# A change to a kernel

A Trainium2 kernel in raw Bass. Each change is traced through the code before it is run; then its result is given, and at the end why.

## The inputs

From the reference program:

~~~python
D_MODEL = 1024
BATCH = 1
SEQ = 256
DEPTH = 2
N_MIXERS = 2
N_HEADS = 16
HEAD_DIM = D_MODEL // N_HEADS
BLOCK_Q = 128
POOL_WINDOWS = (2, 4, 8, 16)
N_POOL_GROUPS = len(POOL_WINDOWS)
POOL_GROUP = D_MODEL // N_POOL_GROUPS
D_FF = 2816
PLE_DIM = 256
EPS = 1e-6
CHUNK = 64
Q_BLOCK = 128
ROPE_THETA = 10000.0
LN_EPS = 1e-5
RMS_EPS = 1e-6
DN_ALPHA = (2 * DEPTH) ** 0.25
DN_BETA = (8 * DEPTH) ** -0.25
N_MLA = (DEPTH + 1) // 2
N_DSA = DEPTH // 2
MLA_HEADS = 8
MLA_NOPE = 128
MLA_ROPE = 64
MLA_V = 128
MLA_Q_RANK = 384
MLA_KV_RANK = 256
MLA_IN = MLA_Q_RANK + MLA_KV_RANK + MLA_ROPE
DSA_HEADS = 8
DSA_HEAD_DIM = D_MODEL // DSA_HEADS
IDX_HEADS = 8
IDX_DIM = 64
DSA_TOPK_MAX = 256
DSA_HD = DSA_HEADS * DSA_HEAD_DIM
DSA_IN = 3 * DSA_HD + IDX_HEADS * IDX_DIM + IDX_DIM + IDX_HEADS
PEER_HEADS = 8
PEER_NKEYS = 128
PEER_EXPERTS = PEER_NKEYS * PEER_NKEYS
PEER_QDIM = 256
PEER_TOPK = 16
PEER_TOK_BLOCK = 128
_drawn_inputs = setup_inputs
def setup_inputs(seed=0):
    out = dict(first_inputs(seed))
    for name, value in second_inputs(seed + 1).items():
        if name != "x":
            out[name + "_2"] = value
    return out
def setup_inputs(seed=0):
    import zlib
    import numpy as np
    out = dict(_drawn_inputs(seed))
    spreads = {}
    factors = {'q_norm': 3.008,
     'k_norm': 3.19,
     'norm_ple': 3.528,
     'mla_q_norm_2': 8.0,
     'mla_kv_norm_2': 8.0}
    for name, (base, spread) in spreads.items():
        noise = np.random.default_rng([zlib.crc32(name.encode()), seed]).standard_normal(out[name].shape)
        drawn = base * np.exp(spread * noise) if base else spread * noise
        out[name] = __import__('jax').numpy.asarray(drawn.astype(out[name].dtype))
    for name, factor in factors.items():
        out[name] = (out[name] * factor).astype(out[name].dtype)
    return out
~~~

## The kernel

This version passes the check below. Parts that the changes do not touch are left out, as marked.

~~~python
import numpy as np
from contextlib import ExitStack, contextmanager
import concourse.bass as bass
from concourse import mybir
F32 = mybir.dt.float32
F32R = mybir.dt.float32r
U32 = mybir.dt.uint32
ALU = mybir.AluOpType
ACT = mybir.ActivationFunctionType
AX_X = mybir.AxisListType.X
P = 128
D = 1024
T = 256
TB = T // P
HALVES = 2
PARTS = TB * HALVES
KD = D // P
# ... lines 18 to 28 left out
NK = 128
K16 = 16
UNIT = 1024
RAW, SPLIT = 6, 4
# ... lines 33 to 39 left out
IDENT, IOTA, HALF, ONE, QG, KG, G_MLA = 0, 128, 256, 257, 258, 259, 260
G_NORM = 265
# ... lines 42 to 49 left out
A_XN, A_SQ = 28672, 30720
# ... lines 51 to 79 left out
    at = 0
    for part, count in unit_plan():
# ... lines 82 to 92 left out
    for at in FFN_AT:
# ... lines 94 to 99 left out
PER_FFN = sum(RELAY_PLAN)
# ... lines 101 to 114 left out
    at = 0
# ... lines 116 to 133 left out
class Tally:
    def __init__(self, eng, start=()):
        self.eng, self.at, self.step, self.i = eng, dict(start), {}, None
    def value(self, sem):
        v = self.at.get(sem.name, 0)
        return v if self.i is None else v + self.step.get(sem.name, 0) * self.i
    def after(self, sem, n=1):
        self.at[sem.name] = self.at.get(sem.name, 0) + n
        return self.value(sem)
    skip = after
    @contextmanager
    def loop(self, turns, steps):
        base = dict(self.at)
        self.step = {s.name: n for s, n in steps}
        with self.eng.Fori(0, turns) as i:
            self.i = i
            yield i
        for name in set(self.at) | set(self.step):
            grew = self.at.get(name, 0) - base.get(name, 0)
            assert grew == self.step.get(name, 0), (name, grew, self.step.get(name, 0))
            self.at[name] = base.get(name, 0) + grew * turns
        self.i, self.step = None, {}
def program(nc, stream, x_in_dram, consts, stickc, poolc, scalec, ropec, lnc, subkeys, out):
    with ExitStack() as ctx:
# ... lines 158 to 168 left out
        act_hi, act_lo = act_both[:, 0], act_both[:, 1]
# ... lines 170 to 175 left out
        def sem(name):
            return ctx.enter_context(nc.semaphore(name))
# ... lines 178 to 180 left out
        small = sb("small", [P, 96])
# ... lines 182 to 186 left out
        ps = ctx.enter_context(nc.psum_tensor("ps", [P, 8, 512], F32))
# ... lines 188 to 191 left out
        x_in = [sem(f"x_in{b}") for b in range(TB)]
        consts_in, stick_in, pool_in, rope_in, ln_in, subkeys_in = (
# ... lines 194 to 199 stand in the diff
        stat_ready = sem("stat_ready")
        mean_ready = sem("mean_ready")
        part_done = sem("part_done")
        var_ready = sem("var_ready")
        rstd_ready = sem("rstd_ready")
        scale_ready = sem("scale_ready")
        rows_ready = sem("rows_ready")
# ... lines 207 to 212 left out
        sum_ready = sem("sum_ready")
        silu_done = sem("silu_done")
        h_ready = sem("h_ready")
# ... lines 216 to 265 left out
        ident = cst[:, IDENT:IDENT + P]
        iota = cst[:, IOTA:IOTA + P]
        def area(at, n):
            return arena[:, at:at + n]
        def tok(at, n):
            return area(at, TB * n).rearrange("p (b n) -> p b n", b=TB)
        def blk(at, n, w=T):
            return area(at, n * w).rearrange("p (k t) -> p k t", k=n)
        def acc(s, n=D):
            return ps[:, 4 * s:4 * s + 4, :].rearrange("p (b h) c -> p b (h c)", b=TB)[:, :, 0:n]
        sq = tok(A_SQ, D)
        xT = blk(A_XN, KD)
# ... lines 278 to 283 stand in the diff
        keep = arena[:, :].rearrange("p (c t) -> p c t", t=T)
        stay, logw = blk(A_STAY, HEADS, PAIR), blk(A_LOGW, HEADS, PAIR)
# ... lines 286 to 289 left out
        neg_tri, neg_ones = area(A_TERMS, P), area(A_TERMS + P, P)
        neg_mask = area(A_TERMS + 2 * P, P)
# ... lines 292 to 311 left out
        gate_cells = nc.dram_tensor("gate_cells", [NK * NK * T, 1], F32)
        token = sb("token", [P, TB])
        cell, experts = hot[:, 0, :].bitcast(U32), hot[:, 1, :]
        both_rows = nc.dram_tensor("both_rows", [NK * NK, 2 * D], F32)
# ... lines 316 to 318 left out
        def half(h):
            return slice(D // HALVES * h, D // HALVES * h + D // HALVES)
# ... lines 321 to 327 left out
        def _(sp):
            for b in range(TB):
                sp.dma_start(x[:, b, :], x_in_dram[P * b:P * b + P, :]).then_inc(x_in[b], 16)
# ... lines 331 to 359 left out
            sp.wait_ge(x_ready, PARTS * 4 * DEPTH + TB * 2 * DEPTH)
# ... lines 361 to 363 left out
        def _(pool):
            t = Tally(pool)
            pool.wait_ge(consts_in, 16)
            def power(src, dst, n, ready=rstd_ready):
                pool.wait_ge(var_ready, t.after(var_ready))
                pool.tensor_tensor(small[:, dst:dst + n], small[:, src:src + n],
                                   cst[:, HALF:HALF + 1].broadcast_to([P, n]), ALU.pow).then_inc(ready, 1)
            def norm(ready=rstd_ready):
                for b in range(TB):
                    power(b, 16 + b, 1, ready)
            def x_changed(n=PARTS):
                pool.wait_ge(x_ready, t.after(x_ready, n))
            def relay(f):
                first = f * PER_FFN
                def load(n):
                    s = (first + n) % RELAY_IN
                    if n >= RELAY_IN:
                        pool.wait_ge(relay_turned, first + n - RELAY_IN + 1)
# ... lines 382 to 385 left out
                for n in range(PER_FFN):
                    s = (first + n) % RELAY_OUT
                    pool.wait_ge(relay_turned, first + n + 1)
                    for a in range(4):
                        rows = both_rows[P * (first + n):P * (first + n) + P, T * a:T * a + T]
# ... lines 391 to 413 left out
            def load_gates(copies):
                rows = gate_cells.rearrange("(c i t) o -> c i (t o)", c=NK, i=NK)
                for b in range(TB):
                    pool.wait_ge(scattered[b], 16 * PICKS // TB)
                for c in range(NK):
                    if c >= GATE_RING:
                        pool.wait_ge(weighted, c - GATE_RING + 1)
                    pool.dma_start(hot[:, c % GATE_RING, :], rows[c]).then_inc(gates_in[c % GATE_RING], 16)
# ... lines 422 to 442 left out
            for i in range(DEPTH):
# ... lines 444 to 448 left out
                if i == 0:
                    pool.dma_start(area(A_STICKC, STICK_COLS), stickc).then_inc(stick_in, 16)
                else:
                    pool.dma_start(area(A_POOLC, 2048), poolc).then_inc(pool_in, 16)
                    pool.dma_start(area(A_SCALE, D), scalec).then_inc(pool_in, 16)
# ... lines 454 to 464 left out
            for i in range(DEPTH):
                at = M_ROPE if i == 0 else S_ROPE
                pool.dma_start(area(at, ROPE_COLS), ropec).then_inc(rope_in, 16)
# ... lines 468 to 475 left out
                pool.dma_start(area(E_SK, 2048), subkeys[i]).then_inc(subkeys_in, 16)
# ... lines 477 to 489 left out
        def _(act):
# ... lines 491 to 495 left out
            def split(n=1):
                for _ in range(n):
                    u = units[0]
                    units[0] += 1
                    act.wait_ge(landed[u % RAW], t.after(landed[u % RAW], 16))
                    free = t.after(unit_used)
                    if u >= SPLIT:
                        act.wait_ge(unit_used, free)
# ... lines 504 to 521 stand in the diff
                    else:
                        for k in (2 * b, 2 * b + 1):
                            ins = act.activation(act_hi[:, k, :], ps[:, 4 + b, (k % 2) * T:(k % 2) * T + T],
                                                 ACT.Copy, scale=cst[:, gain + k:gain + k + 1])
                    ins.then_inc(turned_hi, 1)
            def turned_ln(n):
                for b in range(4):
                    act.wait_ge(turned, t.after(turned))
                    for k in (2 * b, 2 * b + 1):
# ... lines 531 to 534 left out
                    act.activation(act_hi[:, 2 * b:2 * b + 2, :], xT[:, 2 * b:2 * b + 2, :],
                                   ACT.Copy).then_inc(turned_hi, 1)
# ... lines 537 to 544 left out
            def keep_turned(dst, banks, gain=1.0):
                for n, b in enumerate(banks):
                    act.wait_ge(turned, t.after(turned))
                    act.activation(dst[:, 512 * n:512 * n + 512], ps[:, b, :], ACT.Copy,
                                   scale=gain).then_inc(turned_kept, 1)
            def product_done():
                act.wait_ge(unit_used, t.value(unit_used))
            def keep_acc(dst, s, n=D, func=ACT.Copy, roots=0):
# ... lines 553 to 555 left out
                for b in range(TB):
                    scale = small[:, 16 + b:17 + b] if roots else 1.0
                    ins = act.activation(dst[:, b, :], acc(s, n)[:, b, :], func, scale=scale)
                ins.then_inc(acc_kept, 1)
# ... lines 560 to 591 stand in the diff
                def weights_of(p):
                    act.wait_ge(c_done, p + 1)
                    act.activation(logw[:, 2 * p:2 * p + 2, :], logit(p), ACT.Exp).then_inc(w_exp, 1)
                def output_high(p):
                    act.wait_ge(o_done, t.after(o_done))
                    act.activation(act_hi[:, p, :].rearrange("p (b q) -> p b q", b=TB), mixed(p),
                                   ACT.Copy).then_inc(o_hi, 1)
# ... lines 599 to 615 left out
            def heads_high(k, bank):
                act.wait_ge(o_done, t.after(o_done))
                act.activation(act_hi[:, k, :], ps[:, bank, 0:T], ACT.Copy).then_inc(o_hi, 1)
            def attention(sm_at, pt_at):
                sm, pT = blk(sm_at, H2, PAIR), blk(pt_at, H2, PAIR)
                for n in range(H2 + 2):
                    if n < H2:
                        act.wait_ge(max_ready, t.after(max_ready))
                        for b, (lo, hi) in enumerate(((0, P), (P, PAIR))):
                            ins = act.activation(sm[:, n, lo:hi], sm[:, n, lo:hi], ACT.Exp,
                                                 bias=stats[:, 2 * n + b:2 * n + b + 1],
                                                 accum_out=stats[:, 16 + 2 * n + b:17 + 2 * n + b])
                        ins.then_inc(e_done, 1)
                    if 1 <= n <= H2:
                        act.wait_ge(p_turned, t.after(p_turned))
                        act.activation(pT[:, n - 1, :], ps[:, 4 + (n - 1) % 2, 0:PAIR], ACT.Copy).then_inc(p_kept, 1)
                    if n >= 2:
                        heads_high(n - 2, 6 + n % 2)
            def layer_norm():
                for b in range(TB):
                    act.wait_ge(mean_ready, t.after(mean_ready))
                    act.activation(sq[:, b, :], x[:, b, :], ACT.Square,
                                   bias=small[:, 12 + b:13 + b],
                                   accum_out=small[:, 4 + b:5 + b]).then_inc(stat_ready, 1)
            def exp_gates(n, at):
                act.wait_ge(best_ready, t.after(best_ready))
                e = gates[:, at:at + K16]
                act.activation(e, e, ACT.Exp, bias=stats[:, n:n + 1],
                               accum_out=stats[:, 16 + n:17 + n]).then_inc(gates_exp, 1)
            def keep_query(u, used):
                act.wait_ge(unit_used, used + u + 1)
                act.activation(area(E_Q + T * u, T), ps[:, 4 + u % 2, 0:T], ACT.Copy).then_inc(query_kept, 1)
            def keep_scores(h):
                act.wait_ge(scores_done, t.after(scores_done))
                act.activation(area(E_S + 512 * h, 512), ps[:, 6 + h % 2, :], ACT.Copy).then_inc(score_kept, 1)
            def gathered():
# ... lines 652 to 684 left out
                for g in range(PAIRED_GROUPS, len(GROUPS)):
                    gelu(g)
                    if g == PAIRED_GROUPS:
# ... lines 688 to 694 stand in the diff
                    split(KD)
                    relayed(2 * i)
# ... lines 697 to 699 left out
                    keep_turned(area(A_QT, 2048), range(4), cst[:, QG:QG + 1])
                    split(KEY_TURN + 1)
                    keep_turned(area(A_KT, 2048), range(4), cst[:, KG:KG + 1])
# ... lines 703 to 707 left out
                else:
                    split(KD)
# ... lines 710 to 716 stand in the diff
                split(KD)
                relayed(2 * i + 1)
                product_done()
                act.wait_ge(scale_ready, TB * (2 * i + 2))
                for b in range(TB):
                    act.activation(sigma[:, b, :], acc(0)[:, b, :], ACT.Sigmoid,
                                   scale=small[:, 16 + b:17 + b]).then_inc(sigma_ready, 1)
            t.skip(x_ready, PARTS)
            for i in range(DEPTH):
                if i == 0:
                    turned_high()
# ... lines 728 to 730 left out
                if i == 0:
# ... lines 732 to 738 left out
                    for c, (lo, hi) in enumerate(((0, Q_RANK), (Q_RANK, Q_RANK + KV_RANK))):
                        for b in range(TB):
                            ins = act.activation(sq[:, b, lo:hi], c_tok[:, b, lo:hi], ACT.Square,
                                                 accum_out=small[:, 8 + 2 * c + b:9 + 2 * c + b])
                    ins.then_inc(stat_ready, 1)
# ... lines 744 to 770 left out
                else:
# ... lines 772 to 784 left out
                    act.activation(area(S_KIT, T), ps[:, 2, 0:T], ACT.Copy).then_inc(turned_kept, 1)
# ... lines 786 to 833 left out
                def chunk_high(c):
                    act.wait_ge(weighted, c + 1)
                    act.activation(act_hi[:, c % RING, :], keep[:, c, :], ACT.Copy).then_inc(eh_hi, 1)
# ... lines 837 to 845 left out
        def _(dve):
# ... lines 847 to 852 left out
            def split(n=1):
                for _ in range(n):
                    u = units[0]
                    units[0] += 1
                    dve.wait_ge(hi_done, t.after(hi_done))
                    dve.tensor_tensor(w_lo[:, u % RAW, :], raw[:, u % RAW, :],
                                      w_hi[:, u % SPLIT, :].bitcast(F32), ALU.subtract).then_inc(lo_done, 1)
            def product_done(pending=0):
                dve.wait_ge(unit_used, t.at[hi_done.name] + pending - SPLIT)
            def inverse_root(b, squares, eps):
                dve.tensor_scalar(small[:, b:b + 1], squares, 1.0 / D, eps, ALU.mult,
                                  ALU.add).then_inc(var_ready, 1)
                dve.wait_ge(rstd_ready, t.after(rstd_ready))
            def turned_low(gain=None):
                for b in range(4):
                    dve.wait_ge(turned_hi, t.after(turned_hi))
                    if gain is None:
                        ins = dve.tensor_tensor(act_lo[:, 2 * b:2 * b + 2, :].rearrange("p k t -> p (k t)"),
                                                ps[:, 4 + b, :],
                                                act_hi[:, 2 * b:2 * b + 2, :].rearrange("p k t -> p (k t)").bitcast(F32),
                                                ALU.subtract)
                    else:
                        for k in (2 * b, 2 * b + 1):
                            ins = low_with_gain(k, ps[:, 4 + b, (k % 2) * T:(k % 2) * T + T], gain)
                    ins.then_inc(act_ready, 1)
            def low_with_gain(k, src, gain):
                return dve.scalar_tensor_tensor(act_lo[:, k, :], src, cst[:, gain + k:gain + k + 1],
                                                act_hi[:, k, :].bitcast(F32), ALU.mult, ALU.subtract)
            def turned_ln():
                for b in range(4):
                    dve.wait_ge(turned_hi, t.after(turned_hi))
                    dve.tensor_tensor(act_lo[:, 2 * b:2 * b + 2, :], xT[:, 2 * b:2 * b + 2, :],
                                      act_hi[:, 2 * b:2 * b + 2, :].bitcast(F32), ALU.subtract).then_inc(act_ready, 1)
            def variance(b):
                dve.wait_ge(stat_ready, t.after(stat_ready, HALVES))
                at = 8 + HALVES * b
# ... lines 889 to 918 stand in the diff
                def relay(n):
                    dve.wait_ge(relay_in[n % RELAY_IN], 16 * (n // RELAY_IN + 1))
                    if n >= RELAY_OUT:
                        dve.wait_ge(relay_out[n % RELAY_OUT], 64 * (n // RELAY_OUT))
                    dve.transpose(area(A_RELAY_OUT + UNIT * (n % RELAY_OUT), UNIT)
                                  .rearrange("p (c k s) -> p c k s", c=4, k=KD),
                                  area(A_RELAY_IN + UNIT * (n % RELAY_IN), UNIT)
                                  .rearrange("p (k c r) -> p c k r", k=KD, c=4)).then_inc(relay_turned, 1)
                def relays(c):
# ... lines 928 to 938 stand in the diff
                    dve.tensor_tensor(prod[:, s, :], silu[:, s, :], gate_up_sum[:, s, T:2 * T],
                                      ALU.mult).then_inc(h_ready, 1)
                    if not last:
                        split()
                    dve.wait_ge(h_hi_ready, t.after(h_hi_ready))
# ... lines 944 to 958 stand in the diff
                flat = rows.rearrange("p b n -> p (b n)")
                sqf = sq.rearrange("p b n -> p (b n)")
                step(dve.tensor_tensor(sqf, flat, flat, ALU.mult))
                split()
                step(dve.tensor_reduce(small[:, 32:64], sqf.rearrange("p (h d) -> p h d", d=HD), AX_X, ALU.add))
                dve.tensor_scalar(small[:, 32:64], small[:, 32:64], scale, eps, ALU.mult,
                                  ALU.add).then_inc(var_ready, 1)
                split(4)
                dve.wait_ge(rstd_ready, t.after(rstd_ready))
                heads = flat.rearrange("p (h d) -> p h d", d=HD)
                dve.tensor_tensor(heads, heads, small[:, 64:96].unsqueeze(2).broadcast_to([P, 32, HD]),
                                  ALU.mult).then_inc(rows_ready, 1)
# ... lines 971 to 975 left out
            def stick_terms():
# ... lines 977 to 980 left out
                dve.tensor_scalar(neg_ones, area(A_STICKC + PAIR + P, P), -1.0, None, ALU.mult).then_inc(terms_ready, 1)
# ... lines 982 to 1055 left out
            def residual(b, h, c):
                step(dve.scalar_tensor_tensor(x[:, b, c], x[:, b, c], ALPHA, acc(0)[:, b, c], ALU.mult, ALU.add,
                                              accum_out=small[:, 8 + HALVES * b + h:9 + HALVES * b + h]))
            def mean(b):
                at = 8 + HALVES * b
                step(dve.tensor_tensor(small[:, at:at + 1], small[:, at:at + 1], small[:, at + 1:at + 2], ALU.add))
                dve.tensor_scalar(small[:, 12 + b:13 + b], small[:, at:at + 1], -1.0 / D, None,
                                  ALU.mult).then_inc(mean_ready, 1)
            def layer_norm(rows=False, pending=1):
# ... lines 1065 to 1071 stand in the diff
                dve.wait_ge(mean_ready, t.after(mean_ready, TB))
                for b in range(TB):
                    dve.wait_ge(stat_ready, t.after(stat_ready))
                    inverse_root(b, small[:, 4 + b:5 + b], LN_EPS)
                    for h in range(HALVES):
                        dve.tensor_scalar(x[:, b, half(h)], x[:, b, half(h)], small[:, 12 + b:13 + b],
                                          small[:, 16 + b:17 + b], ALU.add, ALU.mult).then_inc(rows_ready, 1)
            def finish_block(b, loaded, value):
                dve.wait_ge(loaded, value)
                xb = x[:, b, :]
                step(dve.tensor_tensor(xb, xb, ln_g, ALU.mult))
                dve.tensor_tensor(xb, xb, ln_b, ALU.add).then_inc(x_ready, 1)
            def finish_x():
                t.after(ln_in, 16)
                for b in range(TB):
                    finish_block(b, ln_in, t.value(ln_in))
# ... lines 1088 to 1094 stand in the diff
                    split(KD)
                    stick_terms()
                    head_norm(q_tok, 1.0, HD * EPS)
                    head_norm(k_tok, 1.0 / HD, EPS)
                    t.skip(acc_kept)
                    stick_breaking()
                    split(KD - 1)
                    for n in range(PARTS):
                        b, c = part(n, 1)
                        dve.tensor_tensor(x[:, b, c], acc(0)[:, b, c], x[:, b, c], ALU.add).then_inc(x_ready, 1)
                else:
                    split(KD)
                    t.skip(acc_kept)
                    turned_low()
                    dve.wait_ge(pool_in, t.after(pool_in, 32))
                    for n in range(PARTS):
# ... lines 1111 to 1122 stand in the diff
                    dve.tensor_tensor(x[:, b, c], sq[:, b, c], x[:, b, c], ALU.add).then_inc(x_ready, 1)
            for i in range(DEPTH):
                if i == 0:
                    turned_low()
# ... lines 1127 to 1131 left out
                if i == 0:
# ... lines 1133 to 1142 left out
                    dve.wait_ge(stat_ready, t.after(stat_ready))
# ... lines 1144 to 1146 left out
                    dve.wait_ge(rstd_ready, t.after(rstd_ready))
# ... lines 1148 to 1151 left out
                    ins.then_inc(rows_ready, 1)
# ... lines 1153 to 1159 left out
                    rope(heads_of(M_ROT, H2, ROPE), heads_of(M_QR, H2, ROPE), heads_of(M_RA, H2, ROPE),
                         heads_of(M_RB, H2, ROPE), tables, 32).then_inc(rows_ready, 1)
# ... lines 1162 to 1166 left out
                else:
# ... lines 1168 to 1179 left out
                    dve.tensor_copy(kid[:, :, IDX:P], kid[:, :, 0:IDX]).then_inc(rows_ready, 1)
                    split(KD)
                    dve.wait_ge(acc_kept, t.after(acc_kept))
                    rope(heads_of(S_QROT, H2, P), heads_of(A_Q, H2, P), heads_of(S_RA, H2, P),
                         heads_of(S_RB, H2, P), wide, 64).then_inc(rows_ready, 1)
# ... lines 1185 to 1206 left out
                    rope(heads_of(S_KROT, H2, P), heads_of(A_K, H2, P), heads_of(S_RA, H2, P),
                         heads_of(S_RB, H2, P), wide, 64).then_inc(rows_ready, 1)
# ... lines 1209 to 1287 left out
                def decode(n):
# ... lines 1289 to 1291 left out
                    for f in range(2):
                        half = eq[:, K16 * f:K16 * f + K16, :]
# ... lines 1294 to 1310 left out
                def merge(n, half):
                    mine, h, b = picks_of(n), n // TB, n % TB
                    first = slice(column(b), column(b) + K16 * h)
# ... lines 1314 to 1340 left out
                def rows_gathered():
# ... lines 1342 to 1346 left out
                    def dot(p, b):
                        dve.wait_ge(row_in[p % ROW_RING], 16 * (p // ROW_RING + 1))
                        dve.scalar_tensor_tensor(
                            row[:, p % ROW_RING, 0:D], row[:, p % ROW_RING, 0:D], 1.0, x_rows[:, b, :], ALU.mult, ALU.mult,
                            accum_out=dots[:, p:p + 1]).then_inc(dot_done, 1)
# ... lines 1352 to 1384 left out
                step(dve.scalar_tensor_tensor(pad[:, X_P1:X_P1 + P], ident, 1.0, iota, ALU.mult, ALU.mult,
                                              accum_out=token[:, 0:1]))
# ... lines 1387 to 1416 left out
        def _(pe):
# ... lines 1418 to 1431 left out
            def rows(set_, n_units, n=D, fresh=True, at=0, then={}, by_part=False, late=()):
# ... lines 1433 to 1447 left out
            def turn(blocks, bank):
                for n, src in enumerate(blocks):
                    for b in range(TB):
                        ins = pe.transpose(ps[:, bank, T * n + P * b:T * n + P * b + P], src[:, b, :], ident)
                ins.then_inc(turned, 1)
# ... lines 1453 to 1460 stand in the diff
                        ins = pe.transpose(ps[:, 4 + k // 2, T * (k % 2) + P * b:T * (k % 2) + P * b + P],
                                           src[:, b, P * k:P * k + P], ident)
                        if b == TB - 1 and k % 2:
                            ins.then_inc(turned, 1)
            def norm(src=sq):
                turn_by_halves(src, rows_ready, t.value(rows_ready))
                t.skip(rows_ready, PARTS)
            def late_norm(changes):
                turn_by_halves(x, x_ready, PARTS * (changes - 1))
            def open_acc():
                for b in range(4):
                    pe.matmul(ps[:, b, :], zero[0:1, :], zero[0:1, :].unsqueeze(1).broadcast_to([1, 4, P]),
                              start=True, stop=False, skip_group_check=True)
            def ffn():
                def features(bank, fresh=False):
                    s = unit()
                    for k in range(KD):
# ... lines 1478 to 1482 left out
                        ins = pe.matmul(ps[:, bank, T:2 * T], low, act_hi[:, k, :], start=False, stop=k == KD - 1,
                                        skip_group_check=True)
                    return ins
                def gate_up(s, fresh=False):
                    features(4 + 2 * s, fresh).then_inc(unit_used, 1)
                    features(5 + 2 * s).then_inc(unit_used, 1)
                def down(s, last=False):
                    pe.wait_ge(h_lo_ready, t.after(h_lo_ready))
                    slot = unit()
                    for b in range(TB):
                        lhs = h_hi[:, s, P * b:P * b + P], h_lo[:, s, P * b:P * b + P]
                        for h in range(HALVES):
                            ins = mm3(ps[:, 2 * b + h, :], lhs, w(slot, 512 * h, 512), False, last,
                                      skip_group_check=True)
                            if last and (b, h) != (TB - 1, HALVES - 1):
# ... lines 1498 to 1505 stand in the diff
                        gate_up(j % 2)
                        down(j % 2)
                t.skip(sum_ready, 2)
# ... lines 1509 to 1554 left out
            def attention(sm_at, pt_at, terms):
# ... lines 1556 to 1588 left out
                        scores(n + 3)
                t.skip(s_used, 4)
# ... lines 1591 to 1597 stand in the diff
                    def turn_keys():
                        pe.wait_ge(rows_ready, t.after(rows_ready))
                        pe.wait_ge(turned_kept, t.after(turned_kept, 4))
                        turn_rows(k_tok, range(4))
                    rows(0, KD)
                    rows(1, KD, fresh=False)
                    pe.wait_ge(acc_kept, t.after(acc_kept))
                    pe.wait_ge(rows_ready, t.after(rows_ready))
                    turn_rows(q_tok, range(4))
                    pe.wait_ge(acc_kept, t.after(acc_kept))
                    rows(1, KD, fresh=False, then={KEY_TURN: turn_keys})
                    stick_breaking()
                    rows(0, KD, fresh=False, by_part=True, late=(KD - 2, KD - 1))
                else:
# ... lines 1612 to 1625 left out
                    for b in range(TB):
                        for g in range(4):
                            dst = ps[:, 2 * b + g // 2, T * (g % 2):T * (g % 2) + T]
                            mm3(dst, a(2 * g, P * b, P), w(s0, T * g, T), True, False)
                            ins = mm3(dst, a(2 * g + 1, P * b, P), w(s1, T * g, T), False, True)
# ... lines 1631 to 1637 stand in the diff
                sp_, s0, s1 = unit(), unit(), unit()
                for b in range(TB):
                    for h in range(HALVES):
                        for n, s in enumerate((s0, s1)):
                            ins = mm3(ps[:, 4 + 2 * b + h, :], w(sp_, T * n + P * b, P), w(s, 512 * h, 512),
                                      n == 0, n == 1)
                        if (b, h) != (TB - 1, HALVES - 1):
                            ins.then_inc(part_done, 1)
                ins.then_inc(unit_used, 3)
            t.skip(x_ready, PARTS * (4 * DEPTH - 1))
            for i in range(DEPTH):
                if i == 0:
                    pe.wait_ge(x_ready, t.after(x_ready, PARTS))
                    turn_by_halves(x)
                else:
                    norm(x)
                if i == 0:
                    c_tok, krd = tok(M_C, 704), tok(M_KRD, P)
                    rows(0, KD, 704)
                    pe.wait_ge(rows_ready, t.after(rows_ready))
# ... lines 1658 to 1686 left out
                    pe.wait_ge(rows_ready, t.after(rows_ready))
# ... lines 1688 to 1695 left out
                else:
                    qiT, kiT = blk(S_IT, 4), area(S_KIT, T)
                    def turn_indexer():
                        pe.wait_ge(acc_kept, t.after(acc_kept))
                        pe.wait_ge(rows_ready, t.after(rows_ready))
# ... lines 1701 to 1721 left out
                    pe.wait_ge(rows_ready, t.after(rows_ready))
                    turn_rows(tok(S_QROT, D), range(4))
                    pe.wait_ge(acc_kept, t.after(acc_kept))
                    pe.wait_ge(rows_ready, t.after(rows_ready))
# ... lines 1726 to 1832 left out
def _columns(w, chunk=P):
# ... lines 1834 to 1911 left out
def _shape_tables():
# ... lines 1913 to 1926 left out
    for at, dim in ((0, ROPE), (512, P)):
        inv = np.float32(10000.0) ** (-np.arange(0, dim, 2, dtype=np.float32) / np.float32(dim))
        ang = np.arange(T, dtype=np.float32)[:, None] * inv[None, :].astype(np.float32)
        half = dim // 2
# ... lines 1931 to 1933 left out
    chunk = np.arange(T) // 64
# ... lines 1935 to 1963 left out
~~~

## The check

Each version is built for the chip and then run in the instruction-level simulator with its race detector on. The run must end, and the outputs must be finite and agree with the reference within bounds. A version can fail by a data race, a semaphore race, a deadlock, NaN or inf, wrong values, a read of memory that it has not written, or a refusal by the build. The simulator fills memory that was never written with NaN and refuses most reads of bytes that still belong to an earlier tile.

## Change 1, to the kernel above

~~~diff
--- before.py
+++ after.py
@@ -194,6 +194,10 @@
             sem(n) for n in ("consts_in", "stick_in", "pool_in", "rope_in", "ln_in", "subkeys_in"))
         first_ln_in = sem("first_ln_in")
         act_step = sem("act_step")
+        gate_ready = sem("gate_ready")
+        roots_spread = sem("roots_spread")
+        roots_kept = sem("roots_kept")
+        half_roots = sem("half_roots")
         sigma_ready = sem("sigma_ready")
         dve_step = sem("dve_step")
         x_ready = sem("x_ready")
@@ -278,6 +282,7 @@
         q_tok, k_tok, v_tok = tok(A_Q, D), tok(A_K, D), tok(A_V, D)
         qT, kT = blk(A_QT, KD), blk(A_KT, KD)
         silu, prod = blk(A_FFN, 2), blk(A_FFN + 2 * T, 2)
+        spread = area(A_XN, T)
         gate_up_sum, gate_up_low = blk(A_FFN + 8 * T, 2, 2 * T), blk(A_FFN + 12 * T, 2, 2 * T)
         def two(a):
             return a.rearrange("p (n t) -> p n t", n=2)
@@ -504,18 +509,20 @@
                     act.activation(w_hi[:, u % SPLIT, :], raw[:, u % RAW, :], ACT.Copy).then_inc(hi_done, 1)
             def unit_steps(n):
                 return [(landed[s], 16 * n // RAW) for s in range(RAW)] + [(unit_used, n)]
-            def squares(first=False):
+            def square(b, h, first=False):
+                if first:
+                    act.wait_ge(x_in[b], 16)
+                else:
+                    act.wait_ge(x_ready, t.after(x_ready))
+                n = 8 + HALVES * b + h
+                act.activation(sq[:, b, half(h)], x[:, b, half(h)], ACT.Square,
+                               accum_out=small[:, n:n + 1]).then_inc(stat_ready, 1)
+            def squares():
                 for b in range(TB):
                     for h in range(HALVES):
-                        if first:
-                            act.wait_ge(x_in[b], 16)
-                        else:
-                            act.wait_ge(x_ready, t.after(x_ready))
-                        n = 8 + HALVES * b + h
-                        act.activation(sq[:, b, half(h)], x[:, b, half(h)], ACT.Square,
-                                       accum_out=small[:, n:n + 1]).then_inc(stat_ready, 1)
-            def turned_high(gain=None, banks=4):
-                for b in range(banks):
+                        square(b, h)
+            def turned_high(gain=None, banks=range(4)):
+                for b in banks:
                     act.wait_ge(turned, t.after(turned))
                     if gain is None:
                         ins = act.activation(act_hi[:, 2 * b:2 * b + 2, :], ps[:, 4 + b, :], ACT.Copy)
@@ -560,32 +567,40 @@
             def relayed(f):
                 for s in range(RELAY_OUT):
                     act.wait_ge(relay_out[s], 64 * len(range(s, (f + 1) * PER_FFN, RELAY_OUT)))
-            def norm(g, pending, first=False):
-                squares(first)
-                split()
+            def early_norm(g, pending, first=False):
+                gain = G_NORM + KD * g
+                square(0, 0, first)
+                square(0, 1, first)
                 if first:
+                    split()
                     act.wait_ge(consts_in, 16)
-                turned_high(G_NORM + KD * g)
-                split(pending - 1)
+                turned_high(gain, range(2))
+                square(1, 0, first)
+                turned_high(gain, range(2, 4))
+                square(1, 1, first)
+                split(pending - first)
             def late_norm(g):
                 turned_high(G_NORM + KD * g)
                 split()
                 squares()
             def ffn():
-                def chunk(s, units_after=1, splits=3):
+                def chunk(s, units_after=1, splits=3, spread_roots=False):
                     act.wait_ge(unit_used, t.value(unit_used) + units_after)
                     act.activation(two(gate_up_low[:, s, :]), ps[:, 4 + 2 * s:6 + 2 * s, T:2 * T],
                                    ACT.Copy).then_inc(low_kept, 1)
                     split()
-                    act.wait_ge(sum_ready, t.after(sum_ready))
+                    if spread_roots:
+                        act.wait_ge(roots_spread, t.after(roots_spread))
+                        act.activation(spread, ps[:, 0, 0:T], ACT.Copy).then_inc(roots_kept, 1)
+                    act.wait_ge(gate_ready, t.after(gate_ready))
                     act.activation(silu[:, s, :], gate_up_sum[:, s, 0:T], ACT.Silu).then_inc(silu_done, 1)
                     split()
                     act.wait_ge(h_ready, t.after(h_ready))
                     act.activation(h_hi[:, s, :], prod[:, s, :], ACT.Copy).then_inc(h_hi_ready, 1)
                     split(splits - 2)
-                chunk(0, 2, 2)
+                chunk(0, 2, 2, True)
                 chunk(1, 2)
-                with t.loop(5, [(h_ready, 4), (sum_ready, 4)] + unit_steps(12)):
+                with t.loop(5, [(h_ready, 4), (gate_ready, 4)] + unit_steps(12)):
                     for j in range(4):
                         chunk(j % 2)
             def stick_breaking():
@@ -688,7 +703,7 @@
                         diagonals(g - 1)
                     diagonals(g)
             for i in range(DEPTH):
-                norm(4 * i, SPLIT if i == 0 else 3, i == 0)
+                early_norm(4 * i, SPLIT if i == 0 else 3, i == 0)
                 ffn()
                 late_norm(4 * i + 1)
                 if i == 0:
@@ -710,7 +725,7 @@
                     relayed(2 * i)
                     keep_acc(q_tok, 0, roots=3)
                     turned_high()
-                norm(4 * i + 2, 1 + i)
+                early_norm(4 * i + 2, 1 + i)
                 ffn()
                 late_norm(4 * i + 3)
                 act.preload_act_table_set("sigmoid_and_others")
@@ -889,30 +904,24 @@
                 step(dve.tensor_tensor(small[:, at:at + 1], small[:, at:at + 1], small[:, at + 1:at + 2], ALU.add))
                 dve.tensor_scalar(small[:, b:b + 1], small[:, at:at + 1], 1.0 / D, EPS, ALU.mult,
                                   ALU.add).then_inc(var_ready, 1)
-            def norm(g, pending, first=False):
-                for b in range(TB):
-                    if b or first:
-                        variance(b)
-                    dve.wait_ge(rstd_ready, t.after(rstd_ready))
-                    for h in range(HALVES):
-                        dve.tensor_scalar(sq[:, b, half(h)], x[:, b, half(h)], small[:, 16 + b:17 + b], None,
-                                          ALU.mult).then_inc(rows_ready, 1)
+            def early_norm(g, pending, first=False):
                 if first:
                     dve.wait_ge(consts_in, 16)
                     split()
                 turned_low(G_NORM + KD * g)
-                split(pending - first)
+                split()
+                for b in range(TB):
+                    variance(b)
+                split(pending - first - 1)
             def late_norm(g, pending):
                 turned_low(G_NORM + KD * g)
                 split(pending)
                 for b in range(TB):
                     variance(b)
-            def part(n, pending, root=True):
+            def part(n, pending):
                 if n < PARTS - 1:
                     dve.wait_ge(part_done, t.after(part_done))
                 else:
-                    if root:
-                        variance(0)
                     product_done(pending)
                 return n // HALVES, half(n % HALVES)
             def ffn():
@@ -928,11 +937,15 @@
                     for _ in range(RELAY_PLAN[c]):
                         relay(relayed[0])
                         relayed[0] += 1
-                def chunk(s, splits=3, last=False):
+                def chunk(s, splits=3, last=False, spread_roots=False):
                     dve.wait_ge(low_kept, t.after(low_kept))
                     dve.tensor_tensor(two(gate_up_sum[:, s, :]), ps[:, 4 + 2 * s:6 + 2 * s, 0:T],
                                       two(gate_up_low[:, s, :]), ALU.add).then_inc(sum_ready, 1)
                     dve.wait_ge(sum_ready, t.after(sum_ready))
+                    if spread_roots:
+                        dve.wait_ge(roots_kept, t.after(roots_kept))
+                    dve.tensor_tensor(gate_up_sum[:, s, 0:T], gate_up_sum[:, s, 0:T], spread,
+                                      ALU.mult).then_inc(gate_ready, 1)
                     if not last:
                         split()
                     dve.wait_ge(silu_done, t.after(silu_done))
@@ -944,15 +957,18 @@
                     dve.tensor_tensor(h_lo[:, s, :], prod[:, s, :], h_hi[:, s, :].bitcast(F32),
                                       ALU.subtract).then_inc(h_lo_ready, 1)
                     split(splits if last else splits - 2)
-                chunk(0, 2)
+                chunk(0, 2, spread_roots=True)
+                dve.wait_ge(rstd_ready, t.after(rstd_ready, TB))
+                dve.tensor_scalar(small[:, 20:22], small[:, 16:18], 0.5, None, ALU.mult).then_inc(half_roots, 1)
+                dve.wait_ge(half_roots, t.after(half_roots))
                 relays(0)
                 for c in range(1, FC - 1):
                     chunk(c % 2)
                     relays(c)
                 chunk(1, 2, True)
                 for n in range(PARTS):
-                    b, c = part(n, 2, False)
-                    dve.scalar_tensor_tensor(x[:, b, c], acc(0)[:, b, c], 0.5, x[:, b, c], ALU.mult,
+                    b, c = part(n, 2)
+                    dve.scalar_tensor_tensor(x[:, b, c], acc(0)[:, b, c], small[:, 20 + b:21 + b], x[:, b, c], ALU.mult,
                                              ALU.add).then_inc(x_ready, 1)
             def head_norm(rows, scale, eps):
                 dve.wait_ge(acc_kept, t.after(acc_kept))
@@ -1065,7 +1081,7 @@
                 if rows:
                     dve.wait_ge(up_used, PICKS)
                 for n in range(PARTS):
-                    b, c = (n // HALVES, half(n % HALVES)) if rows else part(n, pending, False)
+                    b, c = (n // HALVES, half(n % HALVES)) if rows else part(n, pending)
                     residual(b, n % HALVES, c)
                     if n % HALVES == HALVES - 1:
                         mean(b)
@@ -1088,7 +1104,7 @@
             step(dve.memset(zero[:, :].bitcast(F32), 0.0))
             dve.memset(hot[:, :, :], 0.0).then_inc(blank_ready, 1)
             for i in range(DEPTH):
-                norm(4 * i, SPLIT if i == 0 else 3, i == 0)
+                early_norm(4 * i, SPLIT if i == 0 else 3, i == 0)
                 ffn()
                 late_norm(4 * i + 1, 2)
                 if i == 0:
@@ -1111,12 +1127,12 @@
                         b, c = part(n, 2)
                         step(dve.tensor_tensor(sq[:, b, c], acc(0)[:, b, c], area(A_SCALE, D)[:, c], ALU.mult))
                         dve.tensor_tensor(x[:, b, c], sq[:, b, c], x[:, b, c], ALU.add).then_inc(x_ready, 1)
-                norm(4 * i + 2, 1 + i)
+                early_norm(4 * i + 2, 1 + i)
                 ffn()
                 late_norm(4 * i + 3, 2)
                 split(KD)
                 for n in range(PARTS):
-                    b, c = part(n, 3, i == 0)
+                    b, c = part(n, 3)
                     if n % HALVES == 0:
                         dve.wait_ge(sigma_ready, t.after(sigma_ready))
                     step(dve.tensor_tensor(sq[:, b, c], acc(1)[:, b, c], sigma[:, b, c], ALU.mult))
@@ -1453,8 +1469,10 @@
             def turn_rows(src, banks):
                 for n, bank in enumerate(banks):
                     turn([src[:, :, P * k:P * k + P] for k in (2 * n, 2 * n + 1)], bank)
-            def turn_by_halves(src, ready=None, before=0):
+            def turn_by_halves(src, ready=None, before=0, loaded=None):
                 for b in range(TB):
+                    if loaded is not None:
+                        pe.wait_ge(loaded[b], 16)
                     for k in range(KD):
                         if ready is not None and k % (KD // HALVES) == 0:
                             pe.wait_ge(ready, before + HALVES * b + k // (KD // HALVES) + 1)
@@ -1498,8 +1516,14 @@
                                 ins.then_inc(part_done, 1)
                     ins.then_inc(unit_used, 1)
                 gate_up(0, True)
+                pe.wait_ge(rstd_ready, t.after(rstd_ready, TB))
+                for b in range(TB):
+                    root = small[:, 16 + b:17 + b].broadcast_to([P, P])
+                    ins = pe.matmul(ps[:, 0, P * b:P * b + P], root, ident, start=True, stop=True)
+                ins.then_inc(roots_spread, 1)
+                gate_up(1)
+                pe.wait_ge(roots_kept, t.after(roots_kept))
                 open_acc()
-                gate_up(1)
                 with t.loop(5, [(lo_done, 12), (h_lo_ready, 4), (sum_ready, 4)]):
                     for j in range(4):
                         pe.wait_ge(sum_ready, t.after(sum_ready))
@@ -1591,7 +1615,10 @@
                 pe.wait_ge(act_ready, t.after(act_ready, 2))
             pe.wait_ge(consts_in, 16)
             for i in range(DEPTH):
-                norm()
+                if i == 0:
+                    turn_by_halves(x, loaded=x_in)
+                else:
+                    late_norm(4 * i)
                 ffn()
                 late_norm(4 * i + 1)
                 if i == 0:
@@ -1631,7 +1658,9 @@
                             if g % 2 and (b, g) != (TB - 1, 3):
                                 ins.then_inc(part_done, 1)
                     ins.then_inc(unit_used, 2)
-                norm()
+                late_norm(4 * i + 2)
+                if i == 0:
+                    t.skip(rstd_ready, 2)
                 ffn()
                 late_norm(4 * i + 3)
                 rows(0, KD)
~~~

### Trace

1. Hunks in order.
- Semaphores `gate_ready`, `roots_spread`, `roots_kept` and `half_roots` are added.
- `spread = area(A_XN, T)` is arena columns 28672 to 28927.
- ACT `squares` is split into `square(b, h)`, and `turned_high` takes a range of banks.
- ACT `early_norm` interleaves squares, turned banks and splits. `chunk` gets `spread_roots` and waits `gate_ready` instead of `sum_ready`.
- DVE `early_norm` no longer scales x into `sq` and no longer increments `rows_ready`. `part` loses its `variance(0)`.
- DVE `chunk` multiplies the gate by `spread`. `small[:, 20:22]` receives half roots, used in the residual.
- PE `turn_by_halves` gets `loaded`. `ffn` makes a roots matmul into PSUM bank 0 before `open_acc`.
- The PE early norms become `turn_by_halves(x, loaded=x_in)`, `late_norm(4 * i)` and `late_norm(4 * i + 2)`, plus a skip of 2 on `rstd_ready`.

2. Is the algebra kept? x is transposed unscaled, so gate and up both lack the root r of the token. The gate gets `spread` before Silu, and the linear up factor gets r through `small[:, 20 + b]` = 0.5 r on the down product, whose rows are tokens. The matmul with `root` as stationary operand and `ident` moving gives out[m, n] = r[n], the per-token root on every partition. That fits the feature-major gate, with tokens on the free axis at P*b. The mathematics agrees.

3. Is the roots matmul legal? Both operands are SBUF, the output is 128 columns of bank 0, and each half has `start=True`. The second start clears the bank's written bits but no data, and nothing accumulates onto the first half. `open_acc` follows `pe.wait_ge(roots_kept, ...)`, and ACT increments `roots_kept` on the copy that reads bank 0. So bank 0 is not overwritten early.

4. Split counts. ACT first: 1 + (4 - 1) = 4; DVE first: 1 + 1 + (4 - 2) = 4. With pending 3, ACT does 3 and DVE 1 + 2. With pending 1, ACT does 1 and DVE 1 + 0. With pending 2, ACT does 2 and DVE 1 + 1. The engines agree, so `product_done` keeps its targets.

5. Can chunk 0 lock? DVE waits `roots_kept` before its split. ACT gives that after `roots_spread`, and PE gives `roots_spread` after gate_up(0) and two `rstd_ready`. The roots come from Pool after DVE's `variance(0)` and `variance(1)`, both issued before chunk 0. `gate_up(1)`, which may need DVE's later splits, stands after the roots matmul. No cycle shows in printed lines; part of Pool's order is left out.

6. `rstd_ready` in PE: 2 for the first ffn, then head norms of q and k give one each, matched by `t.skip(rstd_ready, 2)` before the second ffn. Late norms are seen by ACT as `scale_ready`, although the Pool call lines are left out. `rows_ready`: DVE dropped 4 per early norm, and PE's dropped `norm()` also removes its skip of PARTS. The counts move together.

7. ACT's turned order: PE increments `turned` only at b = 1 with odd k. The first two need the x part (1, 0), and the last two need (1, 1). ACT's squares (0, 0) and (0, 1) need only earlier parts. No wait in ACT's list precedes something that PE or DVE needs from ACT for that part. This closes without a deadlock.

8. x as a read operand: DVE's next write of x is the ffn residual, after `product_done`, and ACT's squares are covered by `variance` waiting `stat_ready`. Transposes precede the ffn matmuls on PE, whose MATMULs complete in order. For the first norm, `pe.wait_ge(loaded[b], 16)` covers the load.

9. Which PSUM banks do the early transposes overwrite, and who reads them last? The new waits follow x parts as DVE finishes them, so each predecessor matters. The transposes write `ps[:, 4 + k // 2, ...]`: k = 0, 1 in bank 4, k = 2, 3 in bank 5, k = 4, 5 in bank 6, k = 6, 7 in bank 7. After the mixers DVE reads `acc(0)`, banks 0 to 3, which is disjoint. `late_norm(4 * i + 2)` is safe in this respect, and so are the norms after an ffn.

10. The predecessor of `late_norm(4)` at i = 1 is different. It is the tail of i = 0, where PE writes `ps[:, 4 + 2 * b + h, :]` and DVE runs `tensor_tensor(sq[:, b, c], acc(1)[:, b, c], sigma[:, b, c], ALU.mult)`. `acc(1)` is banks 4 to 7: part 0 is bank 4, part 1 bank 5, part 2 bank 6, part 3 bank 7.

11. Values by hand. `late_norm(4)` passes before = 4 * 3 = 12. x_ready reaches 4 after ffn, 8 after the mixer, 12 after the second ffn, and 13 to 16 for these four parts. PE waits for 13 at b = 0, k = 0, then issues k = 0 to 3 with no further wait. Value 13 says only that part 0 is done, so bank 4 is free.
- k = 2 writes bank 5, columns 0 to 127, and k = 3 writes columns 256 to 383, all four quadrants.
- DVE reads all of bank 5 for part 1 after issuing x_ready 13, and its own increment to 14 comes later.
- At k = 4 PE waits for 14, then writes banks 6 and 7, whose readers signal 15 and 16.

12. Could another wait order them? Between the PLE product and these transposes, PE's printed lines are only `ins.then_inc(unit_used, 3)` and the loop head. `turn_by_halves` prints only the `ready` wait. `part_done` and `unit_used` order PE's product before DVE's read, not the read before the next write. The removed form waited for `rows_ready`, which DVE raised only after all four parts had been read. That protection left with the scaling loop. The Trainium skill's PSUM page says a TensorE write and a VectorE read of one bank and quadrant must be separated by a semaphore, and that the hardware does not arbitrate.

13. Remaining places. `spread` is rewritten in the next ffn after new turned banks, well past DVE's chunk reads. Whether other data occupies A_XN or `small[:, 20:22]` is in left-out lines. DVE's in-place gate multiply follows its own `sum_ready` wait, and ACT reads it after `gate_ready`.

14. Weighing: the bank 5 to 7 overwrite is unordered on every schedule at the start of layer 1. Wrong values could follow from the same overlap, but the race detector meets the unordered pair first. The forecast is a data race on PSUM between PE's early transposes and DVE's reads of `acc(1)`.

Verdict before the run: it fails with a data race (chance of passing: 4 in 100).

### Result

The version failed with a data race.

~~~text
PsumBankConflict: PSUM bank conflict (core 0): PE WRITE(ps) and the earlier DVE READ(ps) both use PSUM bank 5, partitions 0-31, and nothing orders them: the earlier instruction is DVE instruction #526 and engine PE is only synchronized with DVE instructions through #525.
Prior Instruction I-9055 : DVE TensorTensor wait:S[part_done]>=11 out=[dt.float32@arena_set+31232:[[32768, 128], [1, 512]]] in=[dt.float32@ps_set+2560:[[4096, 128], [1, 512]], dt.float32@arena_set+512:[[32768, 128], [1, 512]]] op=AluOpType.mult  update:S[dve_step]++1
Current Instruction I-16100 :  PE Matmult out=[dt.float32@ps_set+2560:[[4096, 128], [1, 128]]] in=[dt.float32@cst_set:[[393, 128], [1, 128]], dt.float32@x_set+256:[[2048, 128], [1, 128]]] start_tensor_calc=True stop_tensor_calc=True is_transpose=True tile_size=(128, 128) tile_position=(0, 0) 
~~~

## Trying a fix

Step 11 found it. `ps_set+2560` is bank 5: I-9055 (DVE #526) is part 1's product, `arena_set+31232` its `sq` half. I-16100 turns `x_set+256`, k = 2, knowing DVE only through #525, part 0's addition. PE needs x_ready 16 before layer 1's transposes.

~~~diff
--- before.py
+++ after.py
@@ -1619,4 +1619,5 @@
                     turn_by_halves(x, loaded=x_in)
                 else:
+                    pe.wait_ge(x_ready, PARTS * 4 * i)
                     late_norm(4 * i)
                 ffn()
~~~

At i = 1 the wait asks for 4 * 4 = 16, the last `x_ready` increment of layer 0, so all four reads of `acc(1)` precede the transposes. DVE needs no layer 1 transpose to reach it, and the count in the tally stays unchanged. The mixers' tails read banks 0 to 3 and keep their early transposes. The remaining risk is a later fault over `spread` or `small` in left-out lines. Chance of passing: 85 in 100.

The patched version passed the check.

The run confirms that the added wait cures the unordered reads; nothing ran on a chip. It over-orders: at b = 0, "PE needs x_ready 16 before layer 1's transposes" is true only of k = 6 and 7. k = 0 and 1 need 13, k = 2 and 3 need 14, k = 4 and 5 need 15. The patch gives up layer 1's overlap with DVE's last parts; waits per bank in `turn_by_halves` would keep some.

## Why change 1 failed

The deciding rule is in the message and on the Trainium skill's PSUM page: two engines on one bank and quadrant need an ordering. In the passing kernel the transposes waited for `rows_ready`, raised by scaling instructions that DVE issued after all four reads of `acc(1)`. A chip would be exposed too: the page says that an overlap raises a collision error and spoils reads. That is not run.

The trace in hindsight. Steps 11 and 12 decided it: the per-part values do not cover the banks that the transposes write, and the `rows_ready` protection was lost. Step 5 rested partly on left-out Pool lines, and step 13 left the contents of A_XN and `small[:, 20:22]` open. For A_XN it was wrong to place the question in left-out lines alone: the printed `xT = blk(A_XN, KD)` lies over `spread`, though the calls of `turned_ln`, whose instructions use `xT`, are left out. Step 8 was wrong that the ffn residual's writes of x all follow `product_done`: `part` calls it for the last part only, and the first three wait for `part_done`, which PE's last `down` raises after the transposes, so its conclusion stands. Step 12 overlooked the printed `loaded` wait in `turn_by_halves`, but `late_norm` leaves `loaded` at None, so that wait orders nothing here. The patched version keeps both, and its simulator pass settles them for this check, but not for the chip. Banks 6 and 7, named in steps 11 and 14, are not in the message; the same argument covers them, and no run tested them separately.

To carry over. When a transpose's input wait becomes a finer per-part wait in place of a later producer's signal, check that each value also covers another engine's last access to every PSUM bank and quadrant that is written before the next wait, since blocks of x and banks of the old product need not advance together.
